# A change to a kernel

A Trainium2 kernel in raw Bass. Each change is traced through the code before it is run; then its result is given, and at the end why.

## The inputs

From the reference program:

~~~python
D_MODEL = 1024
BATCH = 1
SEQ = 512
DEPTH = 2
HEAD_DIM = 64
D_MIX = D_MODEL
DN_HEADS = 6
DN_WIDTH = DN_HEADS * HEAD_DIM
FX_HEADS = 6
FX_WIDTH = FX_HEADS * HEAD_DIM
POOL_GROUPS = 4
POOL_WIDTH = D_MIX - DN_WIDTH - FX_WIDTH
POOL_GROUP_DIM = POOL_WIDTH // POOL_GROUPS
POOL_WINDOWS = (2, 4, 8, 16)
CONV_WIDTH = 4
DN_CHUNK = 64
FX_BLOCK = 128
D_FF = 2816
N_EXPERTS = 8
TOP_K = 2
D_FF_EXPERT = 1536
N_DENSE = (DEPTH + 1) // 2
N_MOE = DEPTH // 2
EPS = 1e-6
N_IN = 4 * DN_WIDTH + 2 * DN_HEADS + 3 * FX_WIDTH + FX_HEADS + POOL_WIDTH
F32 = jnp.float32
DEPTH_2 = 1
CHUNK = 64
N_MEM = 256
A_HEADS = 8
A_HEAD_DIM = 64
A_WIDTH = A_HEADS * A_HEAD_DIM
DECAY_LORA = 64
AAA_LORA = 64
GATE_LORA = 128
LNX_EPS = 64e-5
B_BLOCKS = 8
B_WIDTH = 512
B_BLOCK_DIM = B_WIDTH // B_BLOCKS
B_CONV = 4
LRU_C = 8.0
X_HEADS = 4
X_HEAD_DIM = D_MODEL // X_HEADS
FFN_CONV = 3
NORM_EPS = 1e-6
RWKV_COLS = 3 * A_WIDTH + DECAY_LORA + AAA_LORA + GATE_LORA
_drawn_inputs = setup_inputs
def setup_inputs(seed=0):
    out = dict(first_inputs(seed))
    for name, value in second_inputs(seed + 1).items():
        if name != "x":
            out[name + "_2"] = value
    return out
def setup_inputs(seed=0):
    import zlib
    import numpy as np
    out = dict(_drawn_inputs(seed))
    spreads = {}
    factors = {'fx_qnorm': 3.849,
     'fx_knorm': 3.444,
     'b_in_2': 2.725,
     'k_k_2': 8.0,
     'k_a_2': 3.254,
     'lnx_g_2': 4.09,
     'lnx_b_2': 8.0,
     'conv_b_b_2': 3.892,
     'b_rg_a_2': 8.0,
     'b_rg_x_2': 8.0,
     'norm_x_g_2': 8.0,
     'norm_mem_g_2': 7.849,
     'ffn_conv_b_2': 33.618,
     'norm_ffn_g_2': 8.0}
    for name, (base, spread) in spreads.items():
        noise = np.random.default_rng([zlib.crc32(name.encode()), seed]).standard_normal(out[name].shape)
        drawn = base * np.exp(spread * noise) if base else spread * noise
        out[name] = __import__('jax').numpy.asarray(drawn.astype(out[name].dtype))
    for name, factor in factors.items():
        out[name] = (out[name] * factor).astype(out[name].dtype)
    return out
~~~

## The kernel

This version passes the check below. Parts that the changes do not touch are left out, as marked.

~~~python
import math
from contextlib import ExitStack
import concourse.bass as bass
from concourse import mybir
F32 = mybir.dt.float32
F32R = mybir.dt.float32r
ALU = mybir.AluOpType
ACT = mybir.ActivationFunctionType
AX = mybir.AxisListType
P = 128
T = 512
D = 1024
# ... lines 13 to 15 left out
CH = 64
NCH = T // CH
# ... lines 18 to 24 left out
        self.columns = {}
# ... lines 26 to 37 left out
    def sb(self, name, shape, dt=F32):
        self.tensors += 1
        return self.enter_context(self.nc.sbuf_tensor(f"{self.what}_{self.tensors}_{name}", shape, dt))
    def banks(self, n=8):
        return self.enter_context(self.nc.psum_tensor(f"{self.what}_psum", [P, n, BANK], F32))
    def sem(self, name):
        s = self.m.free_sems.pop() if self.m.free_sems else self.nc.alloc_semaphore(f"{name}_{self.what}_{len(self.sems)}")
        self.sems.append(s)
        return s
# ... lines 47 to 54 left out
class Part:
    def __init__(self, sync=None, gpsimd=None, tensor=None, scalar=None, vector=None, start=None, first_tap=None, taps=None,
                 squares=None, sums=None, root=None, scaled=None, steps=None):
        self.sync, self.gpsimd, self.tensor, self.scalar, self.vector = sync, gpsimd, tensor, scalar, vector
        self.start, self.first_tap, self.taps, self.squares, self.sums = start, first_tap, taps, squares, sums
        self.root, self.scaled, self.steps = root, scaled, steps
# ... lines 61 to 89 left out
def setup_phase(m, persist):
    nc = m.nc
    params = row_params(m)
# ... lines 93 to 98 left out
    m.params = persist.sb("params", [P, stages * P])
# ... lines 100 to 107 left out
    with Phase(m, "setup") as ph:
        stage = ph.sb("stage", [P, stages, P])
        xs, rows = ph.sb("xs", [P, TT, D]), ph.sb("rows", [P, 3 * P])
        ps = ph.banks()
# ... lines 112 to 148 left out
        jobs = [(m.xT[:, k, :], k, T) for k in range(DT)] + [(m.params[:, s * P:(s + 1) * P], s, P) for s in range(stages)]
# ... lines 150 to 169 left out
        def _(act):
# ... lines 171 to 173 left out
            for n in range(1, len(jobs), 2):
                dst, bank, w = jobs[n]
# ... lines 176 to 181 left out
    def __init__(self, m, ph, ps, x, gain, hi, lo, n=T, full=None, rstd=None, keep=None):
# ... lines 183 to 185 left out
        self.rstd = rstd if self.known else keep if keep is not None else ph.sb("rstd", [P, n])
# ... lines 187 to 232 left out
    def scale(self, dve, weights):
        for k in range(DT):
            if k in self.weights_before:
                weights(dve, self.weights_before[k])
            dve.wait_ge(self.hi_done, k + 1)
            dve.scalar_tensor_tensor(out=self.lo[:, k, :], in0=self.x[:, k, :], scalar=col(self.m, self.gain, k),
                                     in1=self.hi[:, k, :].bitcast(F32), op0=ALU.mult, op1=ALU.subtract).then_inc(self.done, 1)
# ... lines 240 to 254 left out
        self.tiles, self.hi, self.lo = tiles, hi, lo
# ... lines 256 to 267 left out
    def scale(self, dve, weights):
        for t, y in enumerate(self.tiles):
            if t in self.weights_before:
                weights(dve, self.weights_before[t])
            dve.wait_ge(self.rounded, t + 1)
            dve.tensor_tensor(self.lo[:, t, :], y, self.hi[:, t, :].bitcast(F32), ALU.subtract).then_inc(self.done, 1)
# ... lines 274 to 292 left out
        self.rooted, self.scaled, self.rounded, self.done = (ph.sem(f"z_{n}") for n in ("rooted", "scaled", "rounded", "done"))
# ... lines 294 to 296 left out
        act.activation(self.logs, self.logs, ACT.Exp, scale=-0.5).then_inc(self.rooted, 1)
    def scale(self, dve, weights):
        weights(dve, 0)
        weights(dve, 1)
# ... lines 301 to 319 left out
class Early:
    def __init__(self, m, at):
        self.tile = m.nc.alloc_sbuf_tensor_at("early", [P, EARLY], F32, offset=at)
        self.landed, self.sent = m.nc.alloc_semaphore("early_landed"), 0
# ... lines 324 to 331 left out
class Job:
    def __init__(self, groups, nf, load, hi, lo, dve, act=None, kt=DT, n=T, loads=(1, 1), after=None, tiles_a_group=1):
        self.groups, self.nf, self.load, self.hi, self.lo = groups, nf, load, hi, lo
# ... lines 335 to 341 stand in the diff
        return range(0, self.heads) if q == 0 else range(self.heads, self.nf)
    def view(self, buffer, q):
# ... lines 344 to 346 left out
        tiles = self.half(q)
        return buffer[:, self.kt * P * tiles.start:self.kt * P * tiles.stop].rearrange("p (k n) -> p k n", k=self.kt)
def tile_adder(m, ps, nf):
    def add_tile(dve, g, b, f):
        dst = m.xT[:, g * nf + f, :]
        return dve.tensor_tensor(dst, dst, ps[:, b + f, :], ALU.add)
    return add_tile
def over_groups(eng, groups, body, peel=False, middle=None):
# ... lines 355 to 363 left out
    elif pairs > 1:
# ... lines 365 to 369 left out
def dense_phase(m, make_jobs, what="dense", first=None, then=None, slot_size=SLOT):
    nc = m.nc
    with Phase(m, what) as ph:
# ... lines 373 to 375 left out
        ps = ph.banks()
# ... lines 377 to 383 stand in the diff
        jobs, aside = jobs if isinstance(jobs, tuple) else (jobs, None)
# ... lines 385 to 389 left out
        group0, land0 = [], []
        g = 0
        at = [[0, 0], [0, 0]]
        for job in jobs:
            group0.append(g)
# ... lines 395 to 405 left out
        def bank(j, k):
            return 4 * ((group0[j] + k) % 2)
        def is_last(j, i, k):
            return jobs[j].add_tile is not None and j == len(jobs) - 1 and isinstance(i, int) and 2 * i + k == jobs[j].groups - 1
# ... lines 410 to 497 left out
        def _(act):
            def round_unit(j, i, k, halves=(0, 1)):
                slot, unit, land = place(j, i, k)
                act.wait_ge(full, unit + 1)
                for q in halves:
                    if q == 0 and is_early(j, i, k):
                        act.wait_ge(m.early.landed, early_landed)
# ... lines 505 to 511 stand in the diff
                if n == 0:
# ... lines 513 to 521 left out
        def _(dve):
            dve.nop().then_inc(split, 4)
            dve.nop().then_inc(taken, 2)
            def rest_unit(j, i, k, halves=(0, 1)):
                slot, unit, _ = place(j, i, k)
                for q in halves:
                    dve.wait_ge(rounded, unit * 2 + (q + 1))
                    dve.tensor_tensor(jobs[j].view(w_lo[slot], q), raw_view(j, i, k, q), jobs[j].view(w_hi[slot], q).bitcast(F32),
                                      ALU.subtract).then_inc(split, 1)
            def empty(j, i, k):
# ... lines 532 to 538 stand in the diff
                dve.wait_ge(full, i * 2 + (group0[j] + k + 3))
                dve.wait_ge(taken, i * 2 + (group0[j] + k + 2))
                jobs[j].dve(dve, i * 2 + k, bank(j, k), i * 2 + (k + 1)).then_inc(taken, 1)
            def rest_part(dve, n):
                dve.wait_ge(rounded if n else part_rounded, 1)
                dve.tensor_tensor(part_of(jobs[0].view(w_lo[0], 0), n), part_of(raw_view(0, 0, 0, 0), n),
                                  part_of(jobs[0].view(w_hi[0], 0), n).bitcast(F32), ALU.subtract).then_inc(split if n else part_split, 1)
# ... lines 546 to 673 left out
def swiglu_jobs(m, ph, ps, buffers, norm, gate, up, down, ft, first):
    hid_hi, hid_lo, s, h = buffers
    scaled, silu_done, h_done, h_rounded = (ph.sem(n) for n in ("scaled", "silu_done", "h_done", "h_rounded"))
    def load(g):
        return [k_major(gate)[:, :, bass.ds(g * P, P)], k_major(up)[:, :, bass.ds(g * P, P)]]
    def act(eng, g, b, n, src=None, func=ACT.Silu):
# ... lines 680 to 687 left out
    def dve(eng, g, b, n, gate_of=gate_of):
# ... lines 689 to 695 left out
    nf = 2
    def load_down(g):
        return two_loads(down.rearrange("(k p) n -> p k n", p=P), g * (nf * P), nf)
    def dve_down(eng, g, b, n):
        dst = m.xT[:, bass.ds(g * nf, nf), :]
        return eng.tensor_tensor(dst, dst, ps[:, b:b + nf, :], ALU.add)
    down_job = Job(DT // nf, nf, load_down, hid_hi, hid_lo, dve_down, kt=ft, after=first)
    down_job.add_tile = tile_adder(m, ps, nf)
    return [Job(ft, 2, load, m.act_hi, m.act_lo, dve, act), down_job]
def ffn_phase(m, then):
    gate, up, down = m.ins["ffn_gate"][0], m.ins["ffn_up"][0], m.ins["ffn_down"][0]
    half = 11
    def jobs(ph, ps, norm):
        buffers, jobs = swiglu_buffers(ph, half), []
# ... lines 710 to 717 left out
    m.before = persist.sb("before", [P, CH])
    m.never = persist.sb("never", [P, TT * CH])
    m.level = persist.sb("level", [P, 6, CH])
    m.reset = persist.sb("reset", [P, T])
# ... lines 722 to 728 left out
    for base, step, mult in ((0, 1, -HD), (HD - 1, -1, HD)):
# ... lines 730 to 737 left out
    def step(ins):
        nonlocal n
        n += 1
        ins.then_inc(done, 1)
        pool.wait_ge(done, n)
    def keep(view, base, pattern, mult, op=ALU.is_ge, fill=0.0):
        step(pool.affine_select(out=view, in_=view, compare_op=op, fill=fill, base=base, pattern=pattern,
                                channel_multiplier=mult))
# ... lines 746 to 776 left out
        ps = ph.banks()
# ... lines 778 to 967 left out
        ps = ph.banks()
        u_full, u_new, s_full, s_dec, s_new, crossed, begun, full, kept = (
            ph.sem(s) for s in ("u_full", "u_new", "s_full", "s_dec", "s_new", "crossed", "begun", "full", "kept"))
# ... lines 971 to 1052 left out
def turn_part(m, ph, ps, pairs, n=T, banks=8):
    nt = n // P
    tiles = [(src, dst, tile) for src, dst, k in pairs for tile in range(k)]
    turned, kept = ph.sem("turned"), ph.sem("kept")
# ... lines 1057 to 1063 left out
    def vector(dve):
        for k, (_, dst, tile) in enumerate(tiles):
            dve.wait_ge(turned, k + 1)
            dve.tensor_copy(dst[:, :, tile * P:(tile + 1) * P],
                            ps[:, k % banks, 0:n].rearrange("p (t n) -> p t n", t=nt)).then_inc(kept, 1)
    return Part(tensor=tensor, vector=vector)
# ... lines 1070 to 1079 left out
def plain_job(m, w, first, groups, nf, dst, hi=None, lo=None, **more):
# ... lines 1081 to 1084 left out
        view, norm = more["ps"][:, b:b + nf, 0:size], more.get("norm")
# ... lines 1086 to 1088 left out
    return Job(groups, nf, load, hi if hi is not None else m.act_hi, lo if lo is not None else m.act_lo, dve, n=more.get("n", T))
def add_job(m, w, ps, nf=2):
# ... lines 1091 to 1093 left out
        dst = m.xT[:, bass.ds(g * nf, nf), :]
        return eng.tensor_tensor(dst, dst, ps[:, b:b + nf, :], ALU.add)
    job = Job(DT // nf, nf, load, m.act_hi, m.act_lo, dve)
    job.add_tile = tile_adder(m, ps, nf)
# ... lines 1098 to 1110 left out
        ps = ph.banks()
        landed = [ph.sem(f"landed{s}") for s in range(3)]
        norm = first(ph, ps[:, 7:8])
        norm.weights_before = {1: 0, 4: 1}
        rounded, split, full, taken = (ph.sem(s) for s in ("rounded", "split", "full", "taken"))
# ... lines 1116 to 1121 left out
        N = len(halves)
        bank = lambda g: 4 * (g % 2)
# ... lines 1124 to 1257 left out
    az, zb, kd, qd = dn[:, 0:3], dn[:, 3:6], dn[:, 6:9], cv[:, 6:9]
# ... lines 1259 to 1269 left out
        ph.sem(n) for n in ("tap", "conv", "silu", "squared", "summed", "logged", "rooted", "normed"))
    (fsquared, fsummed, flogged, frooted, fnormed) = (
        ph.sem(n) for n in ("fsquared", "fsummed", "flogged", "frooted", "fnormed"))
    g_act, g_dve, rows_done, spread, made, turned, kept = (
        ph.sem(n) for n in ("g_act", "g_dve", "rows_done", "spread", "made", "turned", "kept"))
    f_act, f_dve, gated = (ph.sem(n) for n in ("f_act", "f_dve", "gated"))
# ... lines 1276 to 1331 left out
    def keep(act, n, dst, p, bank=7):
        act.wait_ge(turned, n)
        act.activation(dst[:, :, p * P:(p + 1) * P], ps[:, bank, :].rearrange("p (t n) -> p t n", t=TT), ACT.Copy).then_inc(kept, 1)
# ... lines 1335 to 1453 left out
    steps = [0]
    def step(dve, ins):
        steps[0] += 1
        ins.then_inc(pooled, 1)
        dve.wait_ge(pooled, steps[0])
# ... lines 1459 to 1548 left out
    def turn(pe, src, p, bank=7):
# ... lines 1550 to 1618 left out
    return Part(sync=sync, gpsimd=gpsimd, scalar=scalar, vector=vector, tensor=tensor, start=start)
def forget_attention_part(m, ph, ps, r, fx, masked):
    H, PIECES = 6, 6 * TT
    q, k, v, v_tok, o_t, q_even, k_even = fx.q, fx.k, fx.v, fx.v_tok, fx.o, fx.q_even, fx.k_even
# ... lines 1623 to 1625 left out
        ph.sem(s) for s in ("v_turned", "v_kept", "even_copied", "even_own", "odd_own", "odd_keys"))
    scored, causal, topped, exped, inverse, normed, turned, kept, out_full, out_kept = (
        ph.sem(s) for s in ("scored", "causal", "topped", "exped", "inverse", "normed", "turned", "kept", "out_full", "out_kept"))
# ... lines 1629 to 1706 left out
    def scalar(act, n):
        if n == -2:
            copy_even(act, 0)
        if n == -1:
            for p in range(3):
                act.wait_ge(v_turned, p + 1)
                act.activation(v_tok[:, :, p * P:(p + 1) * P], ps[:, 4 + p % 2, :].rearrange("p (t n) -> p t n", t=TT),
                               ACT.Copy).then_inc(v_kept, 1)
        if 0 <= n < PIECES:
            h, i = n // TT, n % TT
            act.wait_ge(topped, n + 1)
            if h >= 2:
                act.wait_ge(turned, TT * (h - 1))
                act.wait_ge(normed, TT * (h - 1))
            w = (i + 1) * P
            act.activation(prob[:, TT * (h % 2) + i, 0:w], ps[:, 4 + n % 2, 0:w], ACT.Exp, bias=top[:, h % 2, i:i + 1],
                           accum_out=total[:, h % 2, i:i + 1]).then_inc(exped, 1)
        if 0 <= n - LAG < PIECES:
            h, j = (n - LAG) // TT, (n - LAG) % TT
            act.wait_ge(turned, n - LAG + 1)
            if h >= 2:
                act.wait_ge(out_full, h // 2)
            act.activation(prob_t[:, TT * (h % 2) + j, j * P:T], ps[:, 6, j * P:T], ACT.Copy).then_inc(kept, 1)
        for p in range(1, 3):
            if n == 8 * p - 3:
                act.wait_ge(scored, 8 * p - 4)
                copy_even(act, p)
    def vector(dve, n):
        if 0 <= n - 1 < PIECES:
            h, i = (n - 1) // TT, (n - 1) % TT
            w = (i + 1) * P
            dve.wait_ge(exped, n)
            dve.reciprocal(total[:, h % 2, i:i + 1], total[:, h % 2, i:i + 1]).then_inc(inverse, 1)
            dve.wait_ge(inverse, n)
            row = prob[:, TT * (h % 2) + i, 0:w]
            dve.tensor_scalar(row, row, total[:, h % 2, i:i + 1], None, ALU.mult).then_inc(normed, 1)
        if 0 <= n < PIECES:
            h, i = n // TT, n % TT
            dve.wait_ge(scored, n + 1)
            last = ps[:, 4 + n % 2, i * P:(i + 1) * P]
            dve.tensor_tensor(last, last, m.causal[:, :], ALU.add).then_inc(causal, 1)
            dve.wait_ge(causal, n + 1)
            if n >= 2 * TT:
                dve.wait_ge(exped, n - 2 * TT + 1)
            dve.tensor_reduce(top[:, h % 2, i:i + 1], ps[:, 4 + n % 2, 0:(i + 1) * P], AX.X, ALU.max, negate=True).then_inc(topped, 1)
        if n > LAG + 2 and (n - LAG - 2) % (2 * TT) == 0:
            pair = (n - LAG - 2) // (2 * TT) - 1
            dve.wait_ge(out_full, pair + 1)
            dve.tensor_copy(o_t[:, pair, :], ps[:, 7, :]).then_inc(out_kept, 1)
    part = Part(gpsimd=gpsimd, tensor=tensor, scalar=scalar, vector=vector)
    part.STEPS = PIECES + LAG + 3
    part.exped, part.kept, part.out_kept, part.PIECES, part.PAIRS = exped, kept, out_kept, PIECES, H // 2
# ... lines 1759 to 1767 left out
        ps = ph.banks()
# ... lines 1769 to 2112 left out
        fx.v_tok = dn[:, 6:9].rearrange("p a t -> p (a t)").rearrange("p (t n) -> p t n", t=TT)
# ... lines 2114 to 2122 left out
            r.last = s.sb("last", [P, 3, NCH])
# ... lines 2124 to 2193 left out
        def scalar(act, j, group):
            if group >= 1:
                act.wait_ge(job.taken, job.base + group)
                for k in (2 * group - 2, 2 * group - 1):
                    self.square(act, k)
                    self.round(act, k)
        def vector(dve, j, group):
            if group >= 1:
                dve.wait_ge(job.taken, job.base + group)
                for k in (2 * group - 2, 2 * group - 1):
                    self.weigh(dve, k)
            if group >= 2:
                for k in (2 * group - 4, 2 * group - 3):
                    self.rest(dve, k)
# ... lines 2208 to 2210 left out
        return Part(tensor=lambda pe, j, group, f: None, scalar=scalar, vector=vector, gpsimd=gpsimd)
def route_phase(m, route, x_tok, x_rows, place, lists, table, slots, spare, piece):
    nc = m.nc
    E, N = EXPERTS, ITEM_COLS
# ... lines 2215 to 2229 left out
        chosen_t, run = ph.sb("chosen_t", [P, T]), ph.sb("run", [P, T])
        tall, wide = ph.sb("tall", [P, T]), ph.sb("wide", [P, 3, N])
        tiles, more, begin, end = (ph.sb(n, [P, 1]) for n in ("tiles", "more", "begin", "end"))
        mine, shift, before = (ph.sb(n, [P, N]) for n in ("mine", "shift", "before"))
        RUN, PROB, NTH, ONE = (slice(32 * q, 32 * q + E) for q in range(4))
        DEEP = 3 * 32 + E
        ps = ph.banks()
        (consts, filled, parts, summed, root, full, by_expert_done, logits_full, centred, exped, turned, kept, stored) = (
            ph.sem(n) for n in ("consts", "filled", "parts", "summed", "root", "full", "by_expert_done", "logits_full", "centred", "exped",
                                "turned", "kept", "stored"))
        v_done, t_full, prob_kept, nth_full, ended, made = (
            ph.sem(n) for n in ("v_done", "t_full", "prob_kept", "nth_full", "ended", "made"))
# ... lines 2242 to 2247 left out
        for name, steps in (("prob", 11 + 2 + 2 * TT + 8), ("chosen_t", 1), ("tiles", 2 + 2 * len(LIMITS)), ("wide", 11)):
# ... lines 2249 to 2283 left out
            def keep(some):
                for n in some:
                    t, half = pieces[n]
                    act.wait_ge(turned, n + 1)
                    act.activation(x_tok[:, t, half * BANK:(half + 1) * BANK], ps[:, 2 + n % RING, :], ACT.Copy,
                                   scale=root_tok[:, t:t + 1]).then_inc(kept, 1)
# ... lines 2290 to 2346 left out
            def step(ins):
                nonlocal n
                n += 1
                ins.then_inc(v_done, 1)
                dve.wait_ge(v_done, n)
# ... lines 2352 to 2427 left out
def experts_phase(m, x_rows, y_rows, place, lists, table, slots, spare, piece, then):
# ... lines 2429 to 2449 left out
    with Phase(m, "experts") as ph:
# ... lines 2451 to 2690 left out
        def _(pe):
# ... lines 2692 to 2715 left out
            with pe.Fori(0, items(pe)) as i:
# ... lines 2717 to 2735 left out
                def place_in(v):
                    if v < A:
                        return 0, True, True
                    part = down_units[v - A][1]
                    return 6 * part, part == 0, part == 1
                for v in range(U):
# ... lines 2742 to 2749 left out
                    else:
                        half, part = down_units[v - A]
# ... lines 2752 to 2806 left out
class SideTiles:
    def __init__(self, m, gain, rstd, weights, rows, at):
# ... lines 2809 to 2815 left out
        self.landed, self.stored = ([m.nc.alloc_semaphore(f"{n}{q}") for q in range(2)] for n in ("side_landed", "side_stored"))
# ... lines 2817 to 2822 left out
    def store(self, sp, n):
        sp.wait_ge(self.scaled, n + 1)
        sp.dma_start(self.rows[:, n, :], self.stage[n % 2][:, :]).then_inc(self.stored[n % 2], 16)
# ... lines 2826 to 2839 left out
    def keep(self, act, ps, n):
        act.wait_ge(self.full, n + 1)
        if n >= 2:
            act.wait_ge(self.stored[n % 2], 16 * (n // 2))
        act.activation(self.stage[n % 2][:, :], ps[:, 6 + n % 2, :], ACT.Copy).then_inc(self.kept, 1)
    def scale(self, pool, n):
        pool.wait_ge(self.kept, n + 1)
        pool.tensor_tensor(self.stage[n % 2][:, :], self.stage[n % 2][:, :], self.rstd[:, :], ALU.mult).then_inc(self.scaled, 1)
def rg_part(m, ph, ps, px, py, hi, lo, rg_w, gx, mult, lora_kept):
# ... lines 2849 to 2853 left out
    gelu, out, landed, conv, lam_a, lam_v, full, sig, v_done, a_done = (
# ... lines 2855 to 2859 left out
    bank = lambda n: n % 6
# ... lines 2861 to 2873 left out
    def scalar(act, keep, keys):
# ... lines 2875 to 2887 left out
        act.wait_ge(sig, 2 * N)
        for j in range(N):
            act.activation(mult[:, j, :], ga[:, j, :], ACT.Tanh, scale=neg[:, j:j + 1]).then_inc(a_done, 1)
        keep(act, 0)
        act.wait_ge(lam_v, 4)
        act.wait_ge(a_done, N)
        for j in range(N):
            act.activation(ga[:, j, :], ga[:, j, :], ACT.Exp, scale=lam[:, j:j + 1]).then_inc(a_done, 1)
        act.activation(px[:, :, :], mult[:, :, :], ACT.Ln, bias=m.ones[:, 0:1]).then_inc(a_done, 1)
        keys.logs(act)
        keep(act, 1)
        act.wait_ge(a_done, 2 * N + 1)
        act.activation(px[:, :, :], px[:, :, :], ACT.Exp, scale=-0.5).then_inc(a_done, 1)
# ... lines 2901 to 2911 stand in the diff
                              ALU.add).then_inc(conv, 1)
# ... lines 2913 to 2919 left out
        dve.tensor_tensor(neg[:, :], lam[:, :], neg[:, :], ALU.subtract).then_inc(lam_v, 1)
# ... lines 2921 to 2924 left out
    def gated(dve):
# ... lines 2926 to 2928 left out
    def vector(dve):
        n = 1
        def step(ins):
            nonlocal n
            n += 1
            ins.then_inc(v_done, 1)
            dve.wait_ge(v_done, n)
        dve.wait_ge(v_done, 1)
        dve.wait_ge(a_done, 2 * N + 3)
        step(dve.tensor_tensor(mult[:, :, :], mult[:, :, :], px[:, :, :], ALU.mult))
        step(dve.memset(mult[:, :, 0:1], 1.0))
        step(dve.tensor_tensor(xb[:, :, :], xb[:, :, :], mult[:, :, :], ALU.mult))
        dve.wait_ge(gelu, 1)
        for j in range(N):
            step(dve.tensor_tensor_scan(px[:, j, :], ga[:, j, :], xb[:, j, :], 0.0, ALU.mult, ALU.add))
            step(dve.tensor_tensor(xb[:, j, :], px[:, j, :], py[:, j, :], ALU.mult))
# ... lines 2945 to 2951 stand in the diff
    diff, mixed, curved = ph.sem("diff"), ph.sem("mixed"), ph.sem("curved")
    parts = [(13, 12, 11, 10), (9, 8, 7, 6), (5, 4, 3, 2), (1, 0)]
    hooks = [(1, 0), (1, 1), (2, 0), (2, 1)]
    def vector(dve, j, g):
        if (j, g) not in hooks:
            return
        n = hooks.index((j, g))
        tiles = parts[n]
        first, count = tiles[-1], len(tiles)
        if n == 0:
            dve.wait_ge(job.biased, N)
        else:
            dve.wait_ge(mixed, sum(len(t) for t in parts[:n]))
        x = rw[:, first:first + count]
        dve.tensor_tensor(d[:, 0:count, 1:T], x[:, :, 0:T - 1], x[:, :, 1:T], ALU.subtract).then_inc(diff, 1)
        dve.tensor_scalar(d[:, 0:count, 0:1], x[:, :, 0:1], -1.0, None, ALU.mult).then_inc(diff, 1)
        dve.wait_ge(diff, 2 * n + 2)
        for tile in tiles:
            dve.scalar_tensor_tensor(out=rw[:, tile, :], in0=d[:, tile - first, :], scalar=col(m, "mu_shift", tile), in1=rw[:, tile, :],
                                     op0=ALU.mult, op1=ALU.add).then_inc(mixed, 1)
    def scalar(act, j, g):
        if (j, g) == (2, 0):
            act.wait_ge(mixed, 2)
            act.activation(rw[:, 13, :], rw[:, 13, :], ACT.Sigmoid).then_inc(curved, 1)
            act.activation(rw[0:HD, 12, :], rw[0:HD, 12, :], ACT.Tanh).then_inc(curved, 1)
    return Part(tensor=lambda pe, j, g, f: None, scalar=scalar, vector=vector, gpsimd=lambda pool: None)
def rg_and_keys_phase(m, px, py, hi, lo, rw, side, lora, ld, a, g, rg_w, gx, mult, kk, b, bonus):
    with Phase(m, "rg") as ph:
        ps = ph.banks()
# ... lines 2981 to 2986 stand in the diff
            rg.sync(sp)
            side.load(sp, 0)
            side.load(sp, 1)
# ... lines 2990 to 3000 stand in the diff
            up.tensor(pe)
            side.tensor(pe, ps, 0, range(0, 3))
            for n in range(4):
                rg.tensor(pe, n)
                side.tensor(pe, ps, 0, range(3 + n, 4 + n))
            for n in range(4, 8):
# ... lines 3007 to 3023 stand in the diff
            up.vector(dve)
# ... lines 3025 to 3030 stand in the diff
class LoraWeights:
    def __init__(self, m, at):
# ... lines 3033 to 3035 left out
        self.landed = m.nc.alloc_semaphore("lora_landed")
# ... lines 3037 to 3041 left out
def lora_part(m, ph, ps, rw, ld, a, g, lora):
    wa, wg = lora.wa, lora.wg
    full, kept, scaled = (ph.sem(s) for s in ("lora_full", "lora_kept", "lora_scaled"))
    def tensor(pe):
        pe.wait_ge(lora.landed, 48)
        for n in range(12):
# ... lines 3048 to 3051 left out
            lhs, rhs = ((wa[0:HD, cols], rw[0:HD, 12, :]), (wa[HD:P, cols], rw[HD:P, 12, :]), (wg[:, cols], rw[:, 13, :]))[q]
            pe.matmul(ps[:, n % 6, :], lhs, rhs, start=True, stop=True).then_inc(full, 1)
    def scalar(act):
        for n in range(12):
            q, j = n // 4, n % 4
            act.wait_ge(full, n + 1)
            if q == 2:
                act.activation(g[:, j, :], ps[:, n % 6, :], ACT.Copy).then_inc(kept, 1)
            else:
                dst, name = ((ld, "w0"), (a, "a0"))[q]
                act.activation(dst[:, j, :], ps[:, n % 6, :], ACT.Sigmoid, bias=col(m, name, j)).then_inc(kept, 1)
    def vector(dve):
# ... lines 3064 to 3070 stand in the diff
        self.m, self.r, self.k, self.a, self.kk, self.b, self.rows = m, rw[:, 0:4], rw[:, 4:8], a, kk, b, bonus_rows
# ... lines 3072 to 3078 left out
    def step(self, dve, ins):
        self.n += 1
        ins.then_inc(self.done, 1)
        dve.wait_ge(self.done, self.n)
    def squares(self, dve, kept):
        m, kk, k = self.m, self.kk, self.k
# ... lines 3085 to 3110 left out
    def products(self, dve):
        m, kk = self.m, self.kk
        dve.wait_ge(self.rooted, 2)
        self.step(dve, dve.scalar_tensor_tensor(out=kk[:, :, :], in0=kk[:, :, :], scalar=-2.0 ** 15, in1=self.rows[:, :, :],
                                                op0=ALU.mult, op1=ALU.mult))
        self.step(dve, dve.scalar_tensor_tensor(out=self.b[:, :, :], in0=kk[:, :, :], scalar=-1.0, in1=self.a[:, :, :],
# ... lines 3117 to 3124 left out
            pe.matmul(self.sums[:, j, :], self.m.pair_ones[:, :], self.rows[:, j, :], start=True, stop=True).then_inc(self.summed, 1)
    def bonus(self, dve):
# ... lines 3127 to 3144 stand in the diff
            nonlocal n
# ... lines 3146 to 3185 stand in the diff
            for n, (src, _, j, steps) in enumerate(tiles):
                if n == N:
                    side.tensor(pe, ps, 7)
                if steps:
                    pe.wait_ge(scale.steps, steps)
                if n >= 6:
                    pe.wait_ge(kept, n - 5)
                for t in range(TT):
                    last = pe.transpose(ps[:, n % 6, t * P:(t + 1) * P], src[:, j, t * P:(t + 1) * P], m.ident[:, :])
# ... lines 3195 to 3203 stand in the diff
        @block.vector
        def _(dve):
            scale.vector(dve)
ASIDE_BANKS = (2, 3, 6, 7)
def rw_out_part(m, ph, ps, y, v, bonus, g, sq, hi, lo, rows, mem_hi, mem_lo, scratch):
    N = 4
    lnx_eps, mem_sum = ph.sb("lnx_eps", [P, 1]), ph.sb("mem_sum", [P, 2])
    (summed, centred, squared, logged, rooted, normed, shifted, gated, rounded, lo_done, weighed, eps_done) = (
        ph.sem(f"out_{s}") for s in ("summed", "centred", "squared", "logged", "rooted", "normed", "shifted", "gated", "rounded",
                                     "lo_done", "weighed", "eps_done"))
    mem_landed, mem_squared, mem_logged, mem_rooted, mem_scaled, mem_turned, mem_rounded, mem_done = (
        ph.sem(f"mem_{s}") for s in ("landed", "squared", "logged", "rooted", "scaled", "turned", "rounded", "done"))
    bank = lambda j: ps[:, ASIDE_BANKS[j], :]
# ... lines 3217 to 3274 left out
    def vector(dve, job, group):
# ... lines 3276 to 3293 left out
        if (job, group) == (0, 2):
            for j in range(N):
                dve.wait_ge(rounded, j + 1)
                dve.tensor_tensor(lo[:, j, :], y[:, j, :], hi[:, j, :].bitcast(F32), ALU.subtract).then_inc(lo_done, 1)
        if (job, group) == (3, 2):
            for k in range(DT):
                dve.wait_ge(mem_rounded, 2 * (k // 2) + 2)
                dve.scalar_tensor_tensor(out=mem_lo[:, k, :], in0=mem_bank(k), scalar=col(m, "norm_mem_g", k),
                                         in1=mem_hi[:, k, :].bitcast(F32), op0=ALU.mult, op1=ALU.subtract).then_inc(mem_done, 1)
    part = Part(tensor=tensor, scalar=scalar, vector=vector, gpsimd=gpsimd)
    part.load_memory, part.lo_done, part.tiles = load_memory, lo_done, N
    return part
def bias_job(m, ph, ps, norm, w, first, groups, nf, dst, name, bias0):
    biased = ph.sem("biased")
    def load(g):
        return two_loads(k_major(w), g * (nf * P) + first, nf)
# ... lines 3310 to 3323 stand in the diff
    i = m.ins
    w = i["w_in_2"][0]
    RW = 14
    m.gate_rows = m.nc.dram_tensor("gate_rows", [P, DT, T], F32).ap()
    with Phase(m, "rstd") as top:
        rstd = top.sb("mix_rstd", [P, T])
        with Phase(m, "mix2") as s:
            row_at = lambda n: rows_at + n * T * 4
            rows_at = -(-m.nc.sbuf_base // 32) * 32
            all_rows = s.sb("rows", [P, RW + 4 + 4 + 8, T])
            rw, bonus, g, kkb = (all_rows[:, a:b] for a, b in ((0, RW), (RW, RW + 4), (RW + 4, RW + 8), (RW + 8, RW + 16)))
# ... lines 3335 to 3340 left out
def recurrent_part(m, all_rows, rw, bonus, g, kkb, rstd):
    i = m.ins
    w = i["w_in_2"][0]
    RW = 14
    gate_rows = m.gate_rows
    if True:
        with Phase(m, "recur") as s:
            side = SideTiles(m, "norm_mix_g", rstd, lambda n: k_major(w)[:, :, (RW + 8 + n) * P:(RW + 9 + n) * P], gate_rows, SIDE_AT)
# ... lines 3349 to 3351 left out
            kk, b = kkb[:, 0:4], kkb[:, 4:8]
            to_keys = RW + 8
            start = -(-m.nc.sbuf_base // 32) * 32
            ld_at = start + 32 * NCH + TT * 4 * P * 4 * 4
            fixed = lambda name, shape, at: m.nc.alloc_sbuf_tensor_at(m.name(name), shape, F32, offset=at)
            row = 4 * T * 4
            ld, a, gx, mult = (fixed(name, [P, 4, T], ld_at + n * row) for n, name in enumerate(("ld", "a", "rg_gx", "rg_mult")))
            assert ld_at + 4 * row <= LORA_AT
            rg_w = [fixed(f"rg_w{q}", [P, 4, HD], LORA_AT + 4 * 4 * P * 2 + q * 4 * HD * 4) for q in range(2)]
            with Phase(m, "pxy") as s2:
                px, py = s2.sb("px", [P, 4, T]), s2.sb("py", [P, 4, T])
                def jobs(ph, ps, norm):
# ... lines 3364 to 3369 stand in the diff
            r.last = s.sb("last", [P, 4, NCH])
# ... lines 3371 to 3380 stand in the diff
                r.w_t, r.y_t, r.tz_tok, r.u_tok = kk, rw[:, 4:8], r.a_tok, r.a_tok
                r.qa_t = lambda rows, p, cols: all_rows[rows, p:p + to_keys + 1:to_keys, cols]
# ... lines 3383 to 3385 left out
def merge_part(m, rw, bonus, g, rstd, mem_hi, mem_lo, h_at):
    i = m.ins
    w = i["w_in_2"][0]
    RW = 14
    gate_rows = m.gate_rows
    if True:
        with Phase(m, "merge") as s:
# ... lines 3393 to 3397 left out
            def jobs(ph, ps, norm):
                aside = rw_out_part(m, ph, ps, rw[:, 4:8], rw[:, 8:12], bonus, g, rw[:, 0:4], m.act_hi[:, 0:4], m.act_lo[:, 0:4],
                                    mem_rows, mem_hi, mem_lo, scratch)
                sig, merged, m_hi, times = ph.sem("sig"), ph.sem("merged"), ph.sem("m_hi"), ph.sem("times")
# ... lines 3402 to 3456 left out
def cross_attention_phase(m, q, k, v_tok, o_t, then):
    nc = m.nc
    H, M = 4, 256
    with Phase(m, "cross") as ph:
# ... lines 3461 to 3535 left out
        def _(act):
# ... lines 3537 to 3544 left out
            def keep(h):
                for j in range(2):
                    act.wait_ge(turned, 2 * h + j + 1)
                    if h >= 2:
                        act.wait_ge(out_full, 2 * (h - 1))
                    act.activation(prob_t[:, h % 2, j, :], ps[:, 4 + j, :], ACT.Copy).then_inc(kept, 1)
# ... lines 3551 to 3584 left out
def conv_ffn_phase(m, last):
# ... lines 3586 to 3588 left out
    def all_jobs(ph, ps, norm):
        buffers, conv, wide, result = swiglu_buffers(ph, half), ph.sb("conv", [P, T]), ph.sb("wide", [P, T]), []
        for s in range(2):
# ... lines 3592 to 3604 left out
            def gate_of(eng, g, b, n, gated=gated, tap=tap, param=param):
                eng.tensor_tensor(wide[:, :], ps[:, b, :], norm.rstd[:, :], ALU.mult).then_inc(gated, 1)
                eng.wait_ge(tap[0], n)
                for d in (1, 2):
                    if d == 2:
                        eng.wait_ge(tap[1], n * 2 - 1)
                    ins = eng.scalar_tensor_tensor(out=conv[:, d:T], in0=wide[:, 0:T - d], scalar=param(f"ffn_conv_w_{2 - d}", g),
# ... lines 3612 to 3627 left out
    def scalar(act, j, group):
        if j == 3 and group:
            act.wait_ge(job.taken, job.base + group)
            for k in (2 * group - 2, 2 * group - 1):
                act.activation(last.sq[:, k, :], m.xT[:, k, :], ACT.Square).then_inc(last.squared, 1)
# ... lines 3633 to 3720 left out
def kernel(**inputs):
# ... lines 3722 to 3726 left out
    for name, a in inputs.items():
        a = np.ascontiguousarray(a)
        arrays[f"in_{name}"] = a
        ins[name] = nc.dram_tensor(f"in_{name}", a.shape, mybir.dt.from_np(a.dtype), kind="ExternalInput").ap()
# ... lines 3731 to 3733 left out
~~~

## The check

Each version is built for the chip and then run in the instruction-level simulator with its race detector on. The run must end, and the outputs must be finite and agree with the reference within bounds. A version can fail by a data race, a semaphore race, a deadlock, NaN or inf, wrong values, a read of memory that it has not written, or a refusal by the build. The simulator fills memory that was never written with NaN and refuses most reads of bytes that still belong to an earlier tile.

## Change 1, to the kernel above

~~~diff
--- before.py
+++ after.py
@@ -335,7 +335,7 @@
         self.dve, self.act, self.kt, self.n, self.loads = dve, act, kt, n, loads
         self.after, self.tiles_a_group = after, tiles_a_group
         self.taken, self.base, self.begin, self.needs, self.by_rows = None, None, None, None, False
-        self.add_tile = None
+        self.add_tile = self.act_tile = None
         self.heads = halves_of(nf)[0]
         assert kt * nf * P <= SLOT and 2 <= nf <= 4
     def half(self, q):
@@ -377,7 +377,7 @@
         landed = [[ph.sem(f"landed{s}{q}") for q in range(2)] for s in range(2)]
         first = first and first(ph, ps[:, 7:8])
         rounded, split, full, taken = (ph.sem(s) for s in ("rounded", "split", "full", "taken"))
-        tile_full = ph.sem("tile_full")
+        tile_full, tile_taken = ph.sem("tile_full"), ph.sem("tile_taken")
         if first:
             part_rounded, part_split = ph.sem("part_rounded"), ph.sem("part_split")
         jobs = make_jobs(ph, ps, first)
@@ -505,7 +505,12 @@
                     act.wait_ge(landed[slot][q], land[q])
                     act.activation(jobs[j].view(w_hi[slot], q), raw_view(j, i, k, q), ACT.Copy).then_inc(rounded, 1)
             def empty(j, i, k):
-                if jobs[j].act:
+                if jobs[j].act and is_last(j, i, k):
+                    act.wait_ge(tile_taken, 1)
+                    jobs[j].act_tile(act, i * 2 + k, 0)
+                    act.wait_ge(taken, i * 2 + (group0[j] + k + 3))
+                    jobs[j].act_tile(act, i * 2 + k, 1)
+                elif jobs[j].act:
                     act.wait_ge(full, i * 2 + (group0[j] + k + 3))
                     jobs[j].act(act, i * 2 + k, bank(j, k), i * 2 + (k + 1))
             def round_part(act, n):
@@ -532,7 +537,7 @@
                 if is_last(j, i, k):
                     dve.wait_ge(tile_full, 1)
                     dve.wait_ge(taken, i * 2 + (group0[j] + k + 2))
-                    jobs[j].add_tile(dve, i * 2 + k, bank(j, k), 0)
+                    jobs[j].add_tile(dve, i * 2 + k, bank(j, k), 0).then_inc(tile_taken, 1)
                     dve.wait_ge(full, i * 2 + (group0[j] + k + 3))
                     jobs[j].add_tile(dve, i * 2 + k, bank(j, k), 1).then_inc(taken, 1)
                     return
@@ -2901,11 +2906,12 @@
         keys.roots(act)
         act.activation(mult[:, :, :], mult[:, :, :], ACT.Sqrt, scale=2.0).then_inc(a_done, 1)
         keep(act, 2)
+        keep(act, 3)
         for j in range(N):
             act.wait_ge(v_done, 4 + 2 * (j + 1))
             act.activation(hi[:, j, :], xb[:, j, :], ACT.Copy).then_inc(out, 1)
             if j in (1, 3):
-                keep(act, 3 + j // 2)
+                keep(act, 4 + j // 2)
     def start(dve):
         for j in range(N):
             dve.tensor_scalar(xb[:, j, :], px[:, j, :], col(m, "conv_b_w_3", j), col(m, "conv_b_b", j), ALU.mult,
@@ -2945,7 +2951,9 @@
         for j in range(N):
             dve.wait_ge(out, j + 1)
             step(dve.tensor_tensor(lo[:, j, :], xb[:, j, :], hi[:, j, :].bitcast(F32), ALU.subtract))
-    return Part(sync=sync, tensor=tensor, scalar=scalar, start=start, vector=vector, scaled=gated, steps=sig)
+    part = Part(sync=sync, tensor=tensor, scalar=scalar, start=start, vector=vector, scaled=gated, steps=sig)
+    part.v_done = v_done
+    return part
 def shift_beside(m, ph, rw, job, at):
     N = 14
     d = m.nc.alloc_sbuf_tensor_at(m.name("shift_d"), [P, 4, T], F32, offset=at)
@@ -2981,6 +2989,7 @@
         up = lora_part(m, ph, ps, rw, ld, a, g, lora)
         rg = rg_part(m, ph, ps, px, py, hi, lo, rg_w, gx, mult, up.steps)
         keys = KeysPart(m, ph, ps, rw, a, kk, b, bonus)
+        decays = decays_part(m, ph, ld, gx, mult, up.scaled, rg.v_done)
         block = ph.enter_context(m.nc.Block())
         @block.sync
         def _(sp):
@@ -2990,11 +2999,10 @@
             for n in range(6):
                 side.load(sp, n + 2)
                 side.store(sp, n)
-            side.store(sp, 6)
         @block.gpsimd
         def _(pool):
             side.weigh(pool)
-            for n in range(7):
+            for n in range(6):
                 side.scale(pool, n)
         @block.tensor
         def _(pe):
@@ -3007,17 +3015,16 @@
                 rg.tensor(pe, n)
             side.tensor(pe, ps, 0, range(7, 8))
             keys.sum_squares(pe, rg.steps)
-            for n in range(1, 4):
+            for n in range(1, 5):
                 side.tensor(pe, ps, n)
             keys.sum_products(pe)
-            for n in range(4, 7):
+            for n in range(5, 7):
                 side.tensor(pe, ps, n)
         @block.scalar
         def _(act):
             up.scalar(act)
             rg.scalar(act, lambda act, n: side.keep(act, ps, n), keys)
-            side.keep(act, ps, 5)
-            side.keep(act, ps, 6)
+            decays.scalar(act)
         @block.vector
         def _(dve):
             rg.start(dve)
@@ -3025,6 +3032,7 @@
             keys.squares(dve, up.steps)
             keys.lengths(dve)
             rg.scaled(dve)
+            decays.vector(dve)
             keys.products(dve)
             rg.vector(dve)
             keys.bonus(dve)
@@ -3064,7 +3072,25 @@
         for j in range(4):
             dve.wait_ge(kept, j + 1)
             dve.tensor_scalar(ld[:, j, :], ld[:, j, :], -math.exp(-0.5), None, ALU.mult).then_inc(scaled, 1)
-    return Part(tensor=tensor, scalar=scalar, vector=vector, steps=kept)
+    part = Part(tensor=tensor, scalar=scalar, vector=vector, steps=kept)
+    part.scaled = scaled
+    return part
+def decays_part(m, ph, ld, run, e, ld_scaled, rg_steps):
+    N = 4
+    GATED, MULT_READ = 1, 4
+    scanned, raised = ph.sem("decays_scanned"), ph.sem("decays_raised")
+    def vector(dve):
+        dve.wait_ge(ld_scaled, N)
+        dve.wait_ge(rg_steps, GATED)
+        for j in range(N):
+            dve.tensor_tensor_scan(run[:, j, :], m.reset[:, :], ld[:, j, :], 0.0, ALU.mult, ALU.add).then_inc(scanned, 1)
+    def scalar(act):
+        act.wait_ge(scanned, N)
+        act.wait_ge(rg_steps, MULT_READ)
+        act.activation(e[:, :, :], run[:, :, :], ACT.Exp).then_inc(raised, 1)
+        act.wait_ge(raised, 1)
+        act.activation(run[:, :, :], run[:, :, :], ACT.Exp, scale=-1.0).then_inc(raised, 1)
+    return Part(scalar=scalar, vector=vector)
 class KeysPart:
     BANK0 = 2
     def __init__(self, m, ph, ps, rw, a, kk, b, bonus_rows):
@@ -3127,18 +3153,11 @@
         for j in range(4):
             dve.wait_ge(self.summed, 4 + j + 1)
             self.step(dve, dve.tensor_copy(self.rows[:, j, :], self.sums[:, j, :]))
-def rw_scale_part(m, ph, rw, ld, kk, b, bd, kd, last):
+def rw_scale_part(m, ph, rw, run, e, kk, b, bd, kd, last):
     N = 4
     r, k = rw[:, 0:4], rw[:, 4:8]
-    run, e = ph.sb("run", [P, N, T]), ph.sb("e", [P, N, T])
-    scanned, before, a_done, v_done = (ph.sem(s) for s in ("scanned", "before", "a_done", "v_done"))
+    v_done = ph.sem("v_done")
     chunks = lambda x: x.rearrange("p j (c t) -> p j c t", t=CH)
-    def scalar(act):
-        act.wait_ge(scanned, N)
-        act.activation(e[:, :, :], run[:, :, :], ACT.Exp).then_inc(a_done, 1)
-        act.wait_ge(before, 1)
-        act.activation(ld[:, :, :], ld[:, :, :], ACT.Exp).then_inc(a_done, 1)
-        act.activation(run[:, :, :], run[:, :, :], ACT.Exp, scale=-1.0).then_inc(a_done, 1)
     def vector(dve):
         n = 0
         def step(ins):
@@ -3146,40 +3165,37 @@
             n += 1
             ins.then_inc(v_done, 1)
             dve.wait_ge(v_done, n)
-        for j in range(N):
-            dve.tensor_tensor_scan(run[:, j, :], m.reset[:, :], ld[:, j, :], 0.0, ALU.mult, ALU.add).then_inc(scanned, 1)
-        dve.wait_ge(scanned, N)
-        dve.tensor_tensor(ld[:, :, :], run[:, :, :], ld[:, :, :], ALU.subtract).then_inc(before, 1)
-        dve.wait_ge(a_done, 1)
-        step(dve.tensor_tensor(r[:, :, :], r[:, :, :], e[:, :, :], ALU.mult))
+        later = chunks(kk[:, :, :])[:, :, :, 1:CH].rearrange("p j c t -> p (j c) t")
+        before = chunks(e[:, :, :])[:, :, :, 0:CH - 1].rearrange("p j c t -> p (j c) t")
+        step(dve.tensor_tensor(later, later, before, ALU.mult))
         step(dve.tensor_copy(last[:, :, :], e[:, :, CH - 1:T:CH]))
-        dve.wait_ge(a_done, 2)
-        step(dve.tensor_tensor(kk[:, :, :], kk[:, :, :], ld[:, :, :], ALU.mult))
-        dve.wait_ge(a_done, 3)
         step(dve.tensor_tensor(b[:, :, :], b[:, :, :], run[:, :, :], ALU.mult))
         step(dve.tensor_tensor(k[:, :, :], k[:, :, :], run[:, :, :], ALU.mult))
+        step(dve.tensor_tensor(r[:, :, :], r[:, :, :], e[:, :, :], ALU.mult))
         for j in range(N):
             end = last[:, j, :].unsqueeze(2).to_broadcast([P, NCH, CH])
             step(dve.tensor_tensor(chunks(bd[:, :, :])[:, j], chunks(b[:, :, :])[:, j], end, ALU.mult))
             step(dve.tensor_tensor(chunks(kd[:, :, :])[:, j], chunks(k[:, :, :])[:, j], end, ALU.mult))
-    return Part(scalar=scalar, vector=vector, steps=v_done)
-def rw_scale_and_turn_phase(m, rw, ld, kk, b, bd, kd, v, r, side):
+    return Part(vector=vector, steps=v_done)
+def rw_scale_and_turn_phase(m, rw, run, e, kk, b, bd, kd, v, r, side):
     N = 4
     with Phase(m, "rw_scale") as ph:
         ps = ph.banks()
-        scale = rw_scale_part(m, ph, rw, ld, kk, b, bd, kd, r.last)
+        scale = rw_scale_part(m, ph, rw, run, e, kk, b, bd, kd, r.last)
         turned, kept = ph.sem("turned"), ph.sem("kept")
         block = ph.enter_context(m.nc.Block())
-        tiles = [(v, r.v_tok, j, 0) for j in range(N)] + [(kk, r.a_tok, j, 3) for j in range(N)]
+        tiles = [(v, r.v_tok, j, 0) for j in range(N)] + [(kk, r.a_tok, j, 1) for j in range(N)]
         for j in range(N):
             tiles += [(bd, r.bd_tok, j, 5 + 2 * j + 1), (kd, r.kd_tok, j, 5 + 2 * j + 2)]
         @block.sync
         def _(sp):
+            side.store(sp, 6)
             side.store(sp, 7)
             for q in range(2):
                 sp.wait_ge(side.stored[q], 4 * 16)
         @block.gpsimd
         def _(pool):
+            side.scale(pool, 6)
             side.scale(pool, 7)
         @block.tensor
         def _(pe):
@@ -3195,9 +3211,10 @@
                 last.then_inc(turned, 1)
         @block.scalar
         def _(act):
-            scale.scalar(act)
-            side.keep(act, ps, 7)
+            side.keep(act, ps, 6)
             for n, (_, dst, j, _) in enumerate(tiles):
+                if n == N:
+                    side.keep(act, ps, 7)
                 act.wait_ge(turned, n + 1)
                 act.activation(dst[:, :, j * P:(j + 1) * P], ps[:, n % 6, :].rearrange("p (t n) -> p t n", t=TT),
                                ACT.Copy).then_inc(kept, 1)
@@ -3310,14 +3327,18 @@
     def dve(eng, g, b, n):
         view = ps[:, b:b + nf, :]
         return eng.tensor_tensor(dst[:, bass.ds(g * nf, nf), :], view, norm.times(view, nf), ALU.mult)
+    def act_tile(eng, g, f):
+        c = g * nf + (m.columns[name] + bias0 + f)
+        x = dst[:, bass.ds(g * nf + f, 1), :]
+        eng.activation(x, x, ACT.Identity, bias=m.params[:, bass.ds(c, 1)]).then_inc(biased, 1)
     def act(eng, g, b, n):
         eng.wait_ge(job.taken, n + job.base)
         for f in range(nf):
-            c = g * nf + (m.columns[name] + bias0 + f)
-            x = dst[:, bass.ds(g * nf + f, 1), :]
-            eng.activation(x, x, ACT.Identity, bias=m.params[:, bass.ds(c, 1)]).then_inc(biased, 1)
+            act_tile(eng, g, f)
+    def scale_tile(dve, g, b, f):
+        return dve.tensor_tensor(dst[:, g * nf + f, :], ps[:, b + f, :], norm.rstd[:, :], ALU.mult)
     job = Job(groups, nf, load, m.act_hi, m.act_lo, dve, act)
-    job.biased = biased
+    job.biased, job.scale_tile, job.one_act_tile = biased, scale_tile, act_tile
     return job
 SIDE_AT, LORA_AT = 214_016, 206_016
 def second_mixer(m):
@@ -3364,6 +3385,7 @@
                     rows = bias_job(m, ph, ps, norm, w, 0, 7, 2, rw, "b_in", 0)
                     x, y = (bias_job(m, ph, ps, norm, w, (RW + 4 * q) * P, 2, 2, p, "b_in", RW + 4 * q) for q, p in enumerate((px, py)))
                     x.begin = lora.load
+                    y.add_tile, y.act_tile = y.scale_tile, y.one_act_tile
                     return [rows, x, y], shift_beside(m, ph, rw, rows, SIDE_AT)
                 dense_phase(m, jobs, "proj2", norm_of(m, "norm_mix_g", full=kkb, keep=rstd), slot_size=2 * DT * P)
                 rg_and_keys_phase(m, px, py, m.act_hi[:, 4:8], m.act_lo[:, 4:8], rw, side, lora, ld, a, g, rg_w, gx, mult, kk, b, bonus)
@@ -3371,10 +3393,10 @@
             r.a_tok, r.v_tok, r.bd_tok, r.kd_tok = (s.sb(n, [P, TT, 4 * P]) for n in ("a_tok", "v_tok", "bd_tok", "kd_tok"))
             with Phase(m, "ld") as s3:
                 assert m.nc.sbuf_base <= ld_at
-                s3.sb("room", [P, (ld_at - m.nc.sbuf_base) // 4 + 2 * 4 * T])
+                s3.sb("room", [P, (ld_at - m.nc.sbuf_base) // 4 + 4 * 4 * T])
                 with Phase(m, "bdkd") as s4:
                     kd = s4.sb("kd", [P, 4, T])
-                    rw_scale_and_turn_phase(m, rw, ld, kk, b, a, kd, rw[:, 8:12], r, side)
+                    rw_scale_and_turn_phase(m, rw, gx, mult, kk, b, a, kd, rw[:, 8:12], r, side)
             with Phase(m, "qb") as s5:
                 r.qb = s5.sb("qb", [P, 4, 2, TT, CH])
                 r.k_t, r.a_t, r.b_t, r.q_t, r.r_t = rw[:, 4:8], kk, b, rw[:, 0:4], rw[:, 0:4]
~~~

### Trace

1. The hunks, in order.
 - `Job` gains `act_tile`.
 - `dense_phase` gains the semaphore `tile_taken`.
 - ACT `empty` gains a per-tile branch for the last group, and DVE `empty` increments `tile_taken` on tile 0.
 - `rg_part` does `keep` 2 and 3 after the Sqrt, then 4 and 5 in the loop, and exports `v_done`.
 - `rg_and_keys_phase` adds `decays`. Store 6 and scale 6 leave it, and PE side tiles are split 1-4 and 5-6.
 - `lora_part` exports `scaled`.
 - `decays_part` is new: scans into `gx`, exponentials into `mult`, then in place in `gx`.
 - `rw_scale_part` loses its ACT half, `run` and `e`, and uses a shifted product on `kk`.
 - `rw_scale_and_turn_phase` takes side tile 6 (keep, scale, store).
 - `bias_job` gains `act_tile` and `scale_tile`.
 - `y` sets both, and `room` grows from two rows to four.

2. Is the last group of `y` counted right? `y` is job 2, groups 2, so the last group has i=0, k=1, bank `4*((group0+1)%2)`. With unit u = group0+1, DVE waits `tile_full` 1 and `taken` u+2, writes `py` tile 2 through `scale_tile`, and increments `tile_taken`. It then waits `full` u+3, writes tile 3, and raises `taken` from u+2 to u+3. ACT waits `tile_taken` 1, biases tile 2, waits `taken` i*2+group0+k+3 = u+3, and biases tile 3. The counts agree. Each ACT read follows its own DVE write, and DVE does not touch these tiles afterwards in this phase. The PE lines that raise `tile_full` are left out, but their condition is the printed `is_last`, which now holds for `y`.

3. Operands of `scale_tile`: one PSUM input, `ps[:, b+f, :]`, one SBUF input, `norm.rstd`, and SBUF output, [128, 512] each. That is legal on VectorE, which takes at most one tensor input from PSUM. `rstd` is the `keep` buffer, written by the norm before earlier groups use it. While DVE reads bank b, PE writes bank b+1, so banks differ. Both adders return the instruction, so the chained `then_inc` works. Down jobs have no `act`, so they never enter the new ACT branch.

4. Does the early `return` in DVE `empty` skip the shift work of hooks (2,0), (2,1)? The lines after the `return` hold only the waits and `jobs[j].dve`, so the aside is not called there. Nothing is skipped.

5. `decays.vector`: `ld_scaled` 4 comes from `up.vector`, earlier on DVE. `rg_steps` 1 comes from `gated`, also earlier; `vector` starts at `n = 1`, confirming one increment there. `gx`'s last consumer is the gating product, whose body is left out, and `GATED` waits for it. The four scans write rows 0..3 of `gx` and read `ld` and `m.reset`, with separate rows, so they do not depend on one another.

6. `decays.scalar` needs `scanned` 4 and `v_done` 4. Counting `rg.vector`: 2 is `mult*px`, 3 the memset, 4 is `xb*mult`. At 4, `mult` has been read for the last time; ACT's Ln and Sqrt reads precede those steps through `a_done`. The second Exp overwrites `run` in place after `raised` 1, so the first Exp has finished reading. Nothing waits on `raised` 2 within the phase; the consumers lie in the next phase, behind the block's end.

7. Can the new side order deadlock? The body of `side.tensor` is left out; two alternating banks, 6 and 7, suggest tile n waits for keep n-2. PE tile 3 then needs keep 1, and tile 4 needs keep 2, which follows `keys.roots`; neither needs `keys.products`. ACT keep 3 needs PE tile 3 and `stored[1]` 16 from store 1. `sum_products` then waits for DVE products, which need `rooted` 2, already issued. Keep 4 after j=1 needs PE tile 4, issued before `sum_products`, and store 2. Keep 5 needs PE tile 5, after `sum_products`, whose DVE source precedes `rg.vector`. PE tile 6 needs keep 4. Every chain goes forward, so no cycle appears.

8. Side tile 6 crosses the phase. PE writes bank 6 in the rg phase; ACT `side.keep(act, ps, 6)` reads bank 6 of the next phase's `ps`. Does another write get in first? The turned tiles use `n % 6`, banks 0..5, and side tile 7 uses bank 7, so bank 6 is untouched. Both `banks()` calls take all eight banks, hence the same physical bytes, which PE wrote; `full` 7 is awaited. A different tensor name covers those bytes. The Trainium skill says PSUM data and bits persist even across executes, so the bytes themselves survive. Whether the simulator assigns ownership to raw tensors is the remaining risk.

9. Stores: keep 6 waits `stored[0]` 48, met by stores 0, 2, 4 of the rg phase; keep 7 waits `stored[1]` 48 by 1, 3, 5. Stores 6 and 7 then bring both to 64, which is the sync engine's wait. Pool scales 6 and 7 follow keeps 6 and 7. PE emits side 7 at n=4 before ACT's keep 7 at n=4, and PE's first `kept` wait is at n=6 for 1. This closes.

10. Is the shifted product the same value? `run` restarts at each chunk, so run[t]-ld[t] is run[t-1] for t of 1..63 and 0 at t=0. Multiplying `kk[1:64]` by `e[0:63]` and leaving element 0 alone matches the old factor. `(j c)` merges: j steps 512 = 8*64. `later` overlaps itself exactly in place.

11. Step numbers: 1 kk, 2 last, 3 b, 4 k, 5 r, then bd and kd at 6..13. The tiles wait 1 for `kk`, and 5+2j+1, 5+2j+2. They agree, and each `step` waits before the next, so `last` is read after its write. `bd` is `a`, whose `b` product finished a phase earlier.

12. Space: `row` is 8192 bytes. Old top: ld_at + 2 rows + kd + run + e = ld_at + 5 rows. New top: ld_at + 4 rows + kd = ld_at + 5 rows. `room` covers `gx` at +2 and `mult` at +3, so `kd` begins above both. No growth. The token buffers lie below `ld_at` by the assertion, so run and e survive into the next phase.

13. Weighing: no printed count, hazard or space fails. The riskiest new access is ACT's read of bank 6 across the phase boundary, closed by `act.wait_ge(self.full, n + 1)` and by no transpose using bank 6. Next is the overwrite of `mult`, closed by `act.wait_ge(rg_steps, MULT_READ)`. The forecast is that the version will pass.

Verdict before the run: it passes the check (chance of passing: 77 in 100).

### Result

The version read memory that it had not written, or went out of bounds.

~~~text
RuntimeError: Attempt to read data for psum tensor rw_scale_53_psum (id: 13) accessed memory that's potentially conflicting with
  - rg_50_psum (line 42, 
~~~

## Trying a fix

The message, cut after `line 42,`, says that a read through `rw_scale_53_psum` (id 13) meets bytes belonging to `rg_50_psum`; line 42 is the allocation in `banks`. Step 8 names this risk, and step 13 wrongly closes it. In the rg phase the change leaves PE side tile 6 in `range(5, 7)`, written to bank 6 (6 + 6 % 2), but moves ACT's read to `side.keep(act, ps, 6)` in `rw_scale_and_turn_phase`, whose `ps` is a new tensor never written in that bank. `full` orders the accesses but does not change the owner. Write and read must use one tensor. Keep 6 goes back to rg, after `decays.scalar`. Moving PE tile 6 instead would also move its reads of left-out operands. Scale and store 6 use the fixed SBUF stage and can stay. Tile 7 is written and read in one phase.

~~~diff
--- before.py
+++ after.py
@@ -3026,4 +3026,5 @@
             rg.scalar(act, lambda act, n: side.keep(act, ps, n), keys)
             decays.scalar(act)
+            side.keep(act, ps, 6)
         @block.vector
         def _(dve):
@@ -3212,5 +3213,4 @@
         @block.scalar
         def _(act):
-            side.keep(act, ps, 6)
             for n, (_, dst, j, _) in enumerate(tiles):
                 if n == N:
~~~

Bank 6 is now evacuated through the tensor that PE wrote. Keep 6 waits `full` 7 and `stored[0]` 48, met by stores 0, 2 and 4 inside rg, so it closes there. Scale 6 in the next phase waits `kept` 7 and reads `stage[0]`; keep 7 still waits three odd stores. No space changes. The remaining risk is a fault that the stop hid in the shifted product or in the lifetimes of `gx` and `mult`; passing is likely. Chance of passing: 87 in 100.

The patched version passed the check.

The run confirms that reading bank 6 in rg, through the tensor that PE wrote, clears the refusal; the patched version was not run on a chip. The body of `side.tensor` is left out, so the bank of PE's write is taken from `ps[:, 6 + n % 2, :]` in `keep`; the message as printed names the two tensors and not the bank. The patch cures the ownership fault with no added wait. It gives up one part of the change, the move of tile 6's keep out of rg, while scale and store 6 stay in the later phase. Moving PE's side tile 6 there as well was the other place to mend, and is untested.

## Why change 1 failed

The deciding rule is the check's own: most reads of bytes that still belong to an earlier tile are refused, however well the read is ordered. Before change 1, tile 6 was kept in rg, and only tile 7 moved on, with both its write and its read in the later phase.

On a chip (not run) the bytes would likely be intact: the PSUM page says nothing resets data, and the read waits on `self.full`. Only the checker objects.

The trace in hindsight. Step 8 found the exact access and then let it go. It says "A different tensor name covers those bytes" and "Whether the simulator assigns ownership to raw tensors is the remaining risk". It answered a question about physical bytes, and left open whether surviving data makes a legal read.

The check as printed answers that: the simulator "refuses most reads of bytes that still belong to an earlier tile". The method `banks` makes a fresh `psum_tensor` for each `Phase`, and the later phase has no bank 6 writer. Those three printed facts point to the failure before the run.

Step 13 then dropped the risk that step 8 had left open. It called the read closed by `act.wait_ge(self.full, n + 1)`, but a semaphore wait orders the accesses and does not change which tensor owns the bytes.

The deciding counts hold: `taken` and `full` in step 2, the `v_done` steps in step 6, the stores in step 9 and the five rows in step 12. The patched version keeps all of them.

To carry over. When a change moves the read of a PSUM bank into a later phase that allocates its own banks tensor, check that something writes the bytes to be read under the new name first, or keep the read on the tensor that was written; a semaphore and surviving bytes do not satisfy this checker.
